# A change to a kernel

A Trainium2 kernel in raw Bass. Each change is traced through the code before it is run; then its result is given, and at the end why.

## The inputs

From the reference program:

~~~python
D_MODEL = 1024
BATCH = 1
SEQ = 256
DEPTH = 2
CHUNK = 64
Q_BLOCK = 128
D_MIX = D_MODEL
N_GROUPS = 4
GROUP_WIDTH = D_MIX // N_GROUPS
HEAD_DIM = 64
GROUP_HEADS = GROUP_WIDTH // HEAD_DIM
MLA_Q_LORA = D_MODEL // 4
MLA_KV_LORA = D_MODEL // 8
MLA_NOPE = HEAD_DIM
MLA_ROPE = HEAD_DIM // 2
MLA_V = HEAD_DIM
ROPE_BASE = 10000.0
DIFF_QK = HEAD_DIM // 2
IDX_HEADS = 8
IDX_DIM = 32
TOPK_MAX = 256
CONV_WIDTH = 3
NUM_BUCKETS = 32
MAX_DISTANCE = 128
N_BIAS_HEADS = 2 * GROUP_HEADS + GROUP_HEADS
NORM_EPS = 1e-6
NEG = -1e30
IN_COLS = sum(w for _, w in IN_SPLITS)
GRID_W = 64
CTX_LEN = 256
WIN_H = 8
WIN_W = 16
HD_A = 64
H_A = D_MODEL // 2 // HD_A
H_B = 4
DV_B = D_MODEL // 2 // H_B
DK_B = DV_B // 2
MLSTM_CHUNK = 64
HD_C = 128
H_C = D_MODEL // HD_C
KV_C = max(H_C // 4, 1)
ROPE_THETA = 10000.0
N_EXPERTS = 16
EXP_PER_GROUP = N_EXPERTS // N_GROUPS
TOP_K = 2
D_FF_EXPERT = D_MODEL // 2
N_EVEN = (DEPTH + 1) // 2
N_ODD = DEPTH // 2
D_MIX_2 = H_A * HD_A + H_B * DV_B
def setup_inputs(seed=0):
    out = dict(first_inputs(seed))
    for name, value in second_inputs(seed + 1).items():
        if name != "x":
            out[name + "_2"] = value
    return out
def setup_inputs(seed=0):
    import zlib
    import numpy as np
    out = dict(_drawn_inputs(seed))
    spreads = {}
    factors = {'mla_qa_g': 4.393,
     'mla_kva_g': 2.927,
     'na_q_norm_g_2': 4.927,
     'na_k_norm_g_2': 8.0,
     'na_rpb_2': 64.0,
     'gqa_q_norm_g_2': 8.0,
     'gqa_k_norm_g_2': 7.853}
    for name, (base, spread) in spreads.items():
        noise = np.random.default_rng([zlib.crc32(name.encode()), seed]).standard_normal(out[name].shape)
        drawn = base * np.exp(spread * noise) if base else spread * noise
        out[name] = __import__('jax').numpy.asarray(drawn.astype(out[name].dtype))
    for name, factor in factors.items():
        out[name] = (out[name] * factor).astype(out[name].dtype)
    return out
~~~

## The kernel

This version passes the check below. Parts that the changes do not touch are left out, as marked.

~~~python
import math
from contextlib import ExitStack
import numpy as np
import concourse.bass as bass
from concourse import mybir
F32 = mybir.dt.float32
ALU = mybir.AluOpType
ACT = mybir.ActivationFunctionType
AX = mybir.AxisListType.X
P = 128
D = 1024
KC = D // P
S = 256
T2 = 2 * S
NB = S // P
DEPTH = 2
# ... lines 17 to 26 left out
LAMBDA_INIT = [0.8 - 0.6 * math.exp(-0.3 * l) for l in range(DEPTH)]
# ... lines 28 to 32 left out
EXPERTS = 16
# ... lines 34 to 57 left out
ADA_ROWS = DEPTH * 6 * KC
# ... lines 59 to 65 left out
def constants():
    t = np.zeros((P, CONST_W), np.float32)
# ... lines 68 to 75 left out
    r1 = np.zeros((P, P))
# ... lines 77 to 82 left out
    r2 = np.zeros((P, P))
# ... lines 84 to 92 left out
    put("chunk", np.concatenate([diag, np.zeros((P, P)), diag], 1))
# ... lines 94 to 109 left out
    large = me + (np.log(nf / np.float32(me)) / np.float32(math.log(MAXDIST / me)) * np.float32(nb - me)).astype(np.int32)
# ... lines 111 to 113 left out
    window = np.zeros((32, GRID, P), np.float32)
# ... lines 115 to 121 left out
def build(nc, dr, const_d, window_d, out_d, bias_d, xrow_d, yrow_d):
    with ExitStack() as ctx:
        def sb(name, shape):
            return ctx.enter_context(nc.sbuf_tensor(name, shape, F32))
        def sem(name):
            return ctx.enter_context(nc.semaphore(name))
# ... lines 128 to 136 left out
        mod = sb("mod", [P, DEPTH, 6 * KC, 2])
        gain = sb("gain", [P, DEPTH, 2, 2, KC])
        na_gq = sb("na_gq", [P, 1])
        lam_in = sb("lam_in", [P, DEPTH * 4 * 32])
        lam_prod = sb("lam_prod", [P, DEPTH * 2 * 32])
        lam_sum = sb("lam_sum", [P, DEPTH * 2])
        lam_exp = sb("lam_exp", [P, DEPTH * 2])
        neg_lam = sb("neg_lam", [P, DEPTH])
# ... lines 145 to 151 left out
        sub_g = sb("sub_g", [P, DEPTH])
# ... lines 153 to 221 left out
        hacc = t3(4, 512)
        t3 = phase()
        t3(4 * T2 * 3 + NAH * 6 * GRID + 2 * T2 + 4 * T2 + 4 * 4 * 129)
        g_raw = t3(4, 16)
        g_abs, g_soft = t3(4, 16), t3(4, 16)
        g_in, g_lf = t3(4, 36), t3(4, 36)
        row_store = sb("row_store", [36, 5, T2])
        i_row, f_row, s_row, c_row, m_row = (row_store[:, k, :] for k in range(5))
        col = t3(4, 2, 36)
        qk_t = t3(4, T2)
        wgt = t3(4, T2)
        den = sb("den", [P, 2, 2])
        t4 = phase()
        gq_t = t4(8, S)
        gk_t = t4(2, T2)
        gv = t4(4, S)
        g_sq = t4(2, T2)
        raw = t4(2, T2)
        rsin = t4(2, T2)
        yo_t = t4(8, S)
        t5 = phase()
        h_tok = t5(4, D)
        y_two = t5(4, D)
        x_rows = t5(D)
        xg_t = t5(KC, P)
        silu_t, act_s = t5(FF), t5(FF)
        act_t = t5(4, P)
        y_rows = t5(D)
        score, sel, pick, work = (t5(4, EXPERTS) for _ in range(4))
        spread = t5(4, EXPERTS)
        row_f = t5(2, 4)
        part = t5(2, 4)
        most = t5(1)
        count = t5(EXPERTS)
        pair = t5(16, 6)
        group = t5(4, 4)
        gpick = t5(4, 4)
        top = t5(4)
        top2 = t5(4)
        out_tok = arena[:, 0:NB * D].rearrange("p (b d) -> p b d", b=NB)
        row_of = ctx.enter_context(nc.sbuf_tensor("row_of", [P, 2, 4], mybir.dt.uint32))
        most_i = ctx.enter_context(nc.sbuf_tensor("most_i", [P, 1], mybir.dt.int32))
        zeros = h_t[:, 3 * D:4 * D]
        FAM = ("proj", "score", "turn", "outp")
        bank = {f: [ctx.enter_context(nc.psum_tensor(f"ps_{f}{i}", [P, 512], F32)) for i in range(2)] for f in FAM}
        filled = {f: sem(f"{f}_filled") for f in FAM}
        drained = {f: sem(f"{f}_drained") for f in FAM}
        ring_loaded = [sem(f"ring_loaded{i}") for i in range(RING)]
        setup_loaded = sem("setup_loaded")
        bias_row_stored = sem("bias_row_stored")
        bias_loaded = sem("bias_loaded")
        window_loaded = sem("window_loaded")
        out_stored = sem("out_stored")
        vector_step = sem("vector_step")
        scalar_step = sem("scalar_step")
        x_ready = sem("x_ready")
        sq_ready = sem("sq_ready")
        xn_ready = sem("xn_ready")
        h_ready = sem("h_ready")
        rep_ready = sem("rep_ready")
        lora_sq_ready = sem("lora_sq_ready")
        lora_ready = sem("lora_ready")
        krot_ready = sem("krot_ready")
        qrot_ready = sem("qrot_ready")
        relu_used = sem("relu_used")
        unsel_ready = sem("unsel_ready")
        bias1_ready = sem("bias1_ready")
        rel_row_ready = sem("rel_row_ready")
        max_ready = sem("max_ready")
        probs_scaled = sem("probs_scaled")
        y_ready = sem("y_ready")
        ada_used = sem("ada_used")
        o_sq_ready = sem("o_sq_ready")
        lam_ready = sem("lam_ready")
        lam_exped = sem("lam_exped")
        cond_ready = sem("cond_ready")
        mod_ready = sem("mod_ready")
        near_ready = sem("near_ready")
        head_sq_ready = sem("head_sq_ready")
        head_ready = sem("head_ready")
        gate_abs_ready = sem("gate_abs_ready")
        gate_soft_ready = sem("gate_soft_ready")
        gate_ready = sem("gate_ready")
        scan_ready = sem("scan_ready")
        wgt_ready = sem("wgt_ready")
        wgt_masked = sem("wgt_masked")
        chosen_ready = sem("chosen_ready")
        row_ready = sem("row_ready")
        zeros_ready = sem("zeros_ready")
        zeroed = sem("zeroed")
        scattered = sem("scattered")
        x_loaded = sem("x_loaded")
# ... lines 314 to 322 stand in the diff
        def slot_view(buf, k, n, base=0):
            return ring[:, buf, base:base + k * n].rearrange("p (k n) -> p k n", k=k)
        def add(*parts):
            stream.append(parts)
        PROJ1 = [("a_cq", 256), ("a_ckv", 160), ("c_kidx", 40), ("c_qidx", 256), ("b_q", 256), ("b_k", 256),
                 ("b_v", 256), ("a_gate", 256), "uq", "ukv", ("b_gate", 256), ("c_q", 256), ("c_k", 256),
                 ("c_v", 256), ("c_gate", 256), ("d_b", 256), ("d_c", 256), ("d_h", 256), ("d_gate", 256)]
        for l in range(DEPTH):
            for item in PROJ1:
                if item == "uq":
                    w = dr["mla_w_uq"][l].rearrange("(k p) (h c) -> p k h c", p=P, h=HEADS)
                    add(*[((k * 256, HEADS, NOPE), w[:, k, :, 0:NOPE]) for k in range(2)],
                        *[((512 + k * P, HEADS, ROPE), w[:, k, :, NOPE:NOPE + ROPE]) for k in range(2)])
                elif item == "ukv":
                    w = dr["mla_w_ukv"][l].rearrange("p (h c) -> p h c", h=HEADS)
                    add(((0, HEADS, NOPE), w[:, :, 0:NOPE]), ((256, HEADS, NOPE), w[:, :, NOPE:2 * NOPE]))
                else:
                    add(((0, KC, item[1]), k_cols(dr["w_in"][l], COLS[item[0]], item[1])))
            for c in range(4):
                add(((0, KC, 256), k_cols(dr["w_out"][l], 256 * c, 256)))
        for l in range(DEPTH):
            for c in range(24):
                add(((0, KC, 256), k_cols(dr["ada_w_2"][l], 256 * c, 256)))
        ew = dr["even_w_in_2"][0]
        for c0, n in ([(256 * c, 256) for c in range(6)] + [(3072, 16)] + [(1536 + 256 * c, 256) for c in range(6)]):
            add(((0, KC, n), k_cols(ew, c0, n)))
        for c in range(4):
            add(((0, KC, 256), k_cols(dr["even_w_out_2"][0], 256 * c, 256)))
        MOE = ["moe", "moe"]
        stream.append(MOE[0])
        for c in range(6):
            add(((0, KC, 256), k_cols(dr["odd_w_in_2"][0], 256 * c, 256)))
        for c in range(4):
            add(((0, KC, 256), k_cols(dr["odd_w_out_2"][0], 256 * c, 256)))
        stream.append(MOE[1])
        first_slot, landed, level, n = [], {}, [0] * RING, 0
        for e in stream:
            first_slot.append(n)
# ... lines 361 to 372 left out
        TILES = [T2 // P, S // P]
# ... lines 374 to 406 left out
        block = ctx.enter_context(nc.Block())
        @block.tensor
        def _(pe):
# ... lines 410 to 417 left out
            def weights():
# ... lines 419 to 430 left out
            def feature_major(h, n, t0=0):
                buf = weights()
# ... lines 433 to 445 left out
            def token_major(h, blocks):
                buf = weights()
# ... lines 448 to 520 left out
            for l in range(DEPTH):
# ... lines 522 to 524 left out
                buf = weights()
# ... lines 526 to 532 left out
                buf = weights()
# ... lines 534 to 574 left out
                buf = weights()
# ... lines 576 to 585 left out
                buf = weights()
# ... lines 587 to 650 left out
                for _ in range(4):
                    buf = weights()
# ... lines 653 to 662 left out
            for l in range(DEPTH):
                b = claim("outp")
                for c in range(24):
                    buf = weights()
# ... lines 667 to 694 left out
            for c in range(8):
                if c % 2 == 0:
                    w = slot_view(weights(), KC, 256)
# ... lines 698 to 708 left out
            w = slot_view(weights(), KC, 16)
# ... lines 710 to 808 left out
            for _ in range(4):
                w = slot_view(weights(), KC, 256)
# ... lines 811 to 815 left out
            def experts(l):
# ... lines 817 to 867 left out
                    hidden(e, "proj", 0)
                def act_turned(e):
                    pe.wait_ge(drained["score"], s0 + 1 + 2 * e)
                    b = bank["score"][(s0 + 1) % 2]
                    for j in range(4):
                        last = pe.transpose(b[:, j * P:(j + 1) * P], act_s[:, j * P:(j + 1) * P], ident)
                    last.then_inc(filled["score"], 1)
                def output(e):
                    pe.wait_ge(drained["score"], s0 + 2 + 2 * e)
                    for q in range(2):
                        w = weights_of(e, 4 + q)
                        pe.wait_ge(drained["outp"], o0 + q - 1 + 2 * e)
                        chain(bank["outp"][(o0 + q) % 2][:, :], [(act_t[:, k, :], w[:, k, :]) for k in range(4)]
                              ).then_inc(filled["outp"], 1)
                for f in FAM:
                    got(f, m[f])
                rows_turned(0)
                gate(0)
                hidden(0, "score", 2)
                rows_turned(1)
                with pe.Fori(1, EXPERTS - 1) as e:
                    gate(e)
                    act_turned(e - 1)
                    hidden(e, "score", 2)
                    rows_turned(e + 1)
                    output(e - 1)
                e = EXPERTS - 1
                gate(e)
                act_turned(e - 1)
                hidden(e, "score", 2)
                output(e - 1)
                act_turned(e)
                output(e)
                use["proj"] += EXPERTS
                for f in ("score", "turn", "outp"):
                    use[f] += 2 * EXPERTS
                slot[0] += RING * EXPERTS
                for f in FAM:
                    got(f, use[f])
                pe.wait_ge(row_ready, l + 1)
                more = (TILES[l] - 1) * EXPERTS
                with pe.If(pe.value_load(most_i[0:1, 0:1], min_val=0, max_val=n) > P):
                    wv = [slot_view((n0 + c) % RING, 4, FF) for c in range(RING)]
                    def tile(i, first=False):
                        pe.wait_ge(of_weights[l], 96 + 96 * i)
                        pe.wait_ge(of_x[l], 16 + 16 * i)
                        for q in range(2):
                            for j in range(4):
                                last = pe.transpose(bank["turn"][q][:, j * P:(j + 1) * P],
                                                    x_rows[:, (4 * q + j) * P:(4 * q + j + 1) * P], ident)
                        last.then_inc(of_pe[l], 1)
                        pe.wait_ge(of_dve[l], 1 + 3 * i)
                        for f, c in (("proj", 0), ("score", 2)):
                            last = chain(bank[f][0][:, :], [(xg_t[:, k, :], wv[c + k // 4][:, k % 4, :]) for k in range(KC)])
                        last.then_inc(of_pe[l], 1)
                        pe.wait_ge(of_dve[l], 2 + 3 * i)
                        for j in range(4):
                            last = pe.transpose(bank["score"][1][:, j * P:(j + 1) * P], act_s[:, j * P:(j + 1) * P], ident)
                        last.then_inc(of_pe[l], 1)
                        pe.wait_ge(of_dve[l], 3 + 3 * i)
                        if not first:
                            pe.wait_ge(of_act[l], 2 * i)
                        for q in range(2):
                            last = chain(bank["outp"][q][:, :], [(act_t[:, k, :], wv[4 + q][:, k, :]) for k in range(4)])
                        last.then_inc(of_pe[l], 1)
                    tile(0, True)
                    with pe.Fori(1, more) as i:
                        tile(i)
                for t in range(n // P):
                    pe.wait_ge(mixed, 4 * l + t + 1)
                    for c in range(0, KC, 4):
                        b = claim("turn")
                        for j in range(4):
                            last = pe.transpose(b[:, j * P:(j + 1) * P], h_tok[:, t, (c + j) * P:(c + j + 1) * P], ident)
                        last.then_inc(filled["turn"], 1)
                mark["moe_done", l] = use["turn"]
            mark["x_even"] = use["outp"]
            experts(0)
            norm(h2, T2)
            mixer_input()
            for c in range(6):
                if c < 4:
                    feature_major(h2, S, S)
                else:
                    if c == 4:
                        w = slot_view(weights(), KC, 256)
# ... lines 954 to 980 left out
            for _ in range(4):
                w = slot_view(weights(), KC, 256)
# ... lines 983 to 998 left out
        def _(act):
# ... lines 1000 to 1006 left out
            def step(ins):
                steps[0] += 1
                ins.then_inc(scalar_step, 1)
                act.wait_ge(scalar_step, steps[0])
# ... lines 1011 to 1048 left out
            for l in range(DEPTH):
# ... lines 1050 to 1103 left out
            squares(h1, S, S, (drained["outp"], mark["x", DEPTH]))
# ... lines 1105 to 1200 left out
                act.wait_ge(drained["turn"], mark["hturn", h])
                head_square(ym_t[:, h, :], head_sq)
                head_root(8 + h, P)
            def experts(l, wait):
                n = T2 if l == 0 else S
                h = h_t[:, 0:KC * n].rearrange("p (c t) -> p c t", c=KC)
                squares(h, T2 - n, n, wait)
                rms_root(n)
                shift(h, l, 1, n)
                evac(score[:, 0:n // P, :], ACT.Sigmoid, n // P * EXPERTS)
                for t in range(n // P):
                    for c in range(0, D, 512):
                        evac(h_tok[:, t, c:c + 512])
                m = moe[l]
                p0, s0, o0 = m["proj"], m["score"], m["outp"]
                stored0 = 16 * EXPERTS * l
                def silu(e, first=False):
                    act.wait_ge(filled["proj"], p0 + 1 + e)
                    if not first:
                        act.wait_ge(drained["score"], s0 - 1 + 2 * e)
                    act.activation(silu_t, bank["proj"][p0 % 2][:, :], ACT.Silu).then_inc(drained["proj"], 1)
                def rows_out(e, first=False):
                    if not first:
                        act.wait_ge(y_stored, stored0 + 16 * e)
                    for q in range(2):
                        act.wait_ge(filled["outp"], o0 + q + 1 + 2 * e)
                        act.activation(y_rows[:, q * 512:(q + 1) * 512], bank["outp"][(o0 + q) % 2][:, :], ACT.Copy
                                       ).then_inc(drained["outp"], 1)
                    act.wait_ge(drained["outp"], o0 + 2 + 2 * e)
                    act.dma_start(tile_of(yrow_d, e), y_rows).then_inc(y_stored, 16)
                silu(0, True)
                silu(1)
                rows_out(0, True)
                with act.Fori(2, EXPERTS) as e:
                    silu(e)
                    rows_out(e - 1)
                rows_out(EXPERTS - 1)
                use["proj"] += EXPERTS
                use["score"] += 2 * EXPERTS + 1
                act.wait_ge(row_ready, l + 1)
                more = (TILES[l] - 1) * EXPERTS
                with act.If(act.value_load(most_i[0:1, 0:1], min_val=0, max_val=n) > P):
                    act.wait_ge(y_stored, stored0 + 16 * EXPERTS)
                    def tile(i, first=False):
                        act.wait_ge(of_pe[l], 2 + 4 * i)
                        act.activation(silu_t, bank["proj"][0][:, :], ACT.Silu).then_inc(of_act[l], 1)
                        act.wait_ge(of_pe[l], 4 + 4 * i)
                        if not first:
                            act.wait_ge(of_stored[l], 16 * i)
                        act.activation(y_rows[:, 0:512], bank["outp"][0][:, :], ACT.Copy)
                        act.activation(y_rows[:, 512:D], bank["outp"][1][:, :], ACT.Copy).then_inc(of_act[l], 1)
                        act.wait_ge(of_act[l], 2 + 2 * i)
                        act.dma_start(tile_of(yrow_d, EXPERTS + i), y_rows).then_inc(of_stored[l], 16)
                    tile(0, True)
                    with act.Fori(1, more) as i:
                        tile(i)
            experts(0, (drained["outp"], mark["x_even"]))
            squares(h2, 0, T2, (drained["turn"], mark["moe_done", 0]))
            rms_root(T2)
            shift(h2, 1, 0, T2)
            for c in range(6):
                b = take("proj")
                if c >= 2:
                    act.wait_ge(head_ready, 12 + c - 1)
                head_square(b[:, :], g_sq)
                row = ROW["gqa_q" if c < 4 else "gqa_k"]
                act.activation(raw[:, c % 2, :], b[:, :], ACT.Identity, scale=vec[:, row:row + 1]
                               ).then_inc(drained["proj"], 1)
                head_root(12 + c, P, c >= 4)
            for t in (0, 2):
                evac(gv[:, t:t + 2, :])
            for _ in range(16):
                softmax([(0, T2)])
            experts(1, (drained["outp"], mark["x_odd"]))
        @block.vector
        def _(dve):
            use = {f: 0 for f in FAM}
            steps = [0]
            def take(f):
                k = use[f]
                use[f] += 1
                dve.wait_ge(filled[f], k + 1)
                return bank[f][k % 2]
            def step(ins):
                steps[0] += 1
                ins.then_inc(vector_step, 1)
                dve.wait_ge(vector_step, steps[0])
# ... lines 1288 to 1304 left out
            for l in range(DEPTH):
                step(dve.tensor_scalar(sub_g[:, l:l + 1], col_of("subln", l), 1.0 - LAMBDA_INIT[l], None, ALU.mult))
            lv = lam_in[:, :].rearrange("p (m t d) -> p m t d", m=2 * DEPTH, t=2)
# ... lines 1308 to 1316 left out
            for l in range(DEPTH):
# ... lines 1318 to 1368 left out
            for l in range(DEPTH):
# ... lines 1370 to 1423 left out
                if l == 0:
                    dve.wait_ge(zeroed, 16)
# ... lines 1426 to 1453 left out
            for l in range(DEPTH):
# ... lines 1455 to 1573 left out
            def experts(l):
# ... lines 1575 to 1579 left out
                sc, se, pk, wk = (t[:, 0:nb, :] for t in (score, sel, pick, work))
                g4 = lambda t: t.rearrange("p b (g e) -> p (b g) e", g=4)
                step(dve.tensor_tensor(se, sc, router_b[:, :].unsqueeze(1).to_broadcast([P, nb, EXPERTS]), ALU.add))
                ps = pair[:, 0:4 * nb, :]
                sg = g4(se)
                dve.tensor_tensor(ps[:, :, 0:3], sg[:, :, 0:3], sg[:, :, 1:4], ALU.add)
                dve.tensor_tensor(ps[:, :, 3:5], sg[:, :, 0:2], sg[:, :, 2:4], ALU.add)
                step(dve.tensor_tensor(ps[:, :, 5:6], sg[:, :, 0:1], sg[:, :, 3:4], ALU.add))
                gr, gp = group[:, 0:nb, :], gpick[:, 0:nb, :]
                step(dve.tensor_reduce(gr.rearrange("p b g -> p (b g)"), ps, AX, ALU.max))
                tp, tq = top[:, 0:nb], top2[:, 0:nb]
                rank = cst("rank")
                def first_largest(src, out, w):
                    bc = lambda t: t.unsqueeze(2).to_broadcast([P, nb, w])
                    rk = rank[:, EXPERTS - w:EXPERTS].unsqueeze(1).to_broadcast([P, nb, w])
                    step(dve.tensor_reduce(tp, src, AX, ALU.max))
                    step(dve.tensor_tensor(out, src, bc(tp), ALU.is_equal))
                    step(dve.tensor_tensor(out, out, rk, ALU.mult))
                    step(dve.tensor_reduce(tp, out, AX, ALU.max))
                    step(dve.tensor_tensor(out, out, bc(tp), ALU.is_equal))
                first_largest(gr, gp, 4)
                gb = gp.rearrange("p b g -> p (b g)").unsqueeze(2).to_broadcast([P, 4 * nb, 4])
                step(dve.tensor_tensor(g4(wk), g4(se), gb, ALU.mult))
                step(dve.tensor_scalar(gp, gp, -1.0, 1e30, ALU.add, ALU.mult))
                step(dve.tensor_tensor(g4(wk), g4(wk), gb, ALU.add))
                first_largest(wk, pk, EXPERTS)
                step(dve.scalar_tensor_tensor(out=wk, in0=pk, scalar=GONE, in1=wk, op0=ALU.mult, op1=ALU.add))
                first_largest(wk, se, EXPERTS)
                sp = spread[:, 0:nb, :]
                dve.tensor_tensor(sp, pk, se, ALU.add).then_inc(chosen_ready, 1)
                one, two = part[:, 0, 0:nb], part[:, 1, 0:nb]
                step(dve.tensor_tensor(wk, pk, sc, ALU.mult))
                step(dve.tensor_reduce(one, wk, AX, ALU.add))
                step(dve.tensor_tensor(wk, se, sc, ALU.mult))
                step(dve.tensor_reduce(two, wk, AX, ALU.add))
                step(dve.tensor_tensor(tp, one, two, ALU.add))
                step(dve.reciprocal(tq, tp))
                step(dve.tensor_tensor(part[:, :, 0:nb], part[:, :, 0:nb], tq.unsqueeze(1).to_broadcast([P, 2, nb]), ALU.mult))
                m = moe[l]
# ... lines 1619 to 1625 stand in the diff
                step(dve.tensor_tensor(wk, wk, b[:, 0:nb * EXPERTS].rearrange("p (b e) -> p b e", b=nb), ALU.add))
                step(dve.tensor_reduce(most, count, AX, ALU.max))
                rw = spread[:, 0:nb, :]
                step(dve.tensor_tensor(rw, wk, cst("base").unsqueeze(1).to_broadcast([P, nb, EXPERTS]), ALU.add))
                for s in range(1, TILES[l]):
                    step(dve.tensor_scalar(sc, wk, float(s * P), float(FIRST - P), ALU.is_ge, ALU.mult))
                    step(dve.tensor_tensor(rw, rw, sc, ALU.add))
                wk = rw
                step(dve.tensor_tensor(pk, pk, wk, ALU.mult))
                step(dve.tensor_reduce(row_f[:, 0, 0:nb], pk, AX, ALU.add))
                step(dve.tensor_tensor(se, se, wk, ALU.mult))
                dve.tensor_reduce(row_f[:, 1, 0:nb], se, AX, ALU.add).then_inc(drained["score"], 1)
                dve.wait_ge(drained["score"], s0)
                step(dve.tensor_copy(most_i[:, :], most))
                dve.tensor_copy(row_of[:, :, 0:nb], row_f[:, :, 0:nb]).then_inc(row_ready, 1)
                def rows_in(e):
                    for q in range(2):
                        dve.wait_ge(filled["turn"], t0 + q + 1 + 2 * e)
                        dve.tensor_copy(xg_t[:, 4 * q:4 * q + 4, :].rearrange("p c t -> p (c t)"),
                                        bank["turn"][(t0 + q) % 2][:, :]).then_inc(drained["turn"], 1)
                def product(e):
                    dve.wait_ge(drained["proj"], p0 + 1 + e)
                    dve.wait_ge(filled["score"], s0 + 1 + 2 * e)
                    dve.tensor_tensor(act_s, silu_t, bank["score"][s0 % 2][:, :], ALU.mult).then_inc(drained["score"], 1)
                def product_turned(e):
                    dve.wait_ge(filled["score"], s0 + 2 + 2 * e)
                    dve.tensor_copy(act_t.rearrange("p c t -> p (c t)"), bank["score"][(s0 + 1) % 2][:, :]
                                    ).then_inc(drained["score"], 1)
                rows_in(0)
                product(0)
                rows_in(1)
                with dve.Fori(1, EXPERTS - 1) as e:
                    product_turned(e - 1)
                    product(e)
                    rows_in(e + 1)
                e = EXPERTS - 1
                product_turned(e - 1)
                product(e)
                product_turned(e)
                use["proj"] += EXPERTS
                for f in ("score", "turn", "outp"):
                    use[f] += 2 * EXPERTS
                more = (TILES[l] - 1) * EXPERTS
                with dve.If(dve.value_load(most_i[0:1, 0:1], min_val=0, max_val=n) > P):
                    with dve.Fori(0, more) as i:
                        dve.wait_ge(of_pe[l], 1 + 4 * i)
                        dve.tensor_copy(xg_t[:, 0:4, :].rearrange("p c t -> p (c t)"), bank["turn"][0][:, :])
                        dve.tensor_copy(xg_t[:, 4:8, :].rearrange("p c t -> p (c t)"), bank["turn"][1][:, :]
                                        ).then_inc(of_dve[l], 1)
                        dve.wait_ge(of_pe[l], 2 + 4 * i)
                        dve.wait_ge(of_act[l], 1 + 2 * i)
                        dve.tensor_tensor(act_s, silu_t, bank["score"][0][:, :], ALU.mult).then_inc(of_dve[l], 1)
                        dve.wait_ge(of_pe[l], 3 + 4 * i)
                        dve.tensor_copy(act_t.rearrange("p c t -> p (c t)"), bank["score"][1][:, :]
                                        ).then_inc(of_dve[l], 1)
                for t in range(nb):
                    dve.wait_ge(gathered[t], 32 * l + 32)
                    step(dve.tensor_scalar(h_tok[:, t, :], h_tok[:, t, :], part[:, 0, t:t + 1], None, ALU.mult))
                    dve.scalar_tensor_tensor(out=h_tok[:, t, :], in0=y_two[:, t, :], scalar=part[:, 1, t:t + 1],
                                             in1=h_tok[:, t, :], op0=ALU.mult, op1=ALU.add).then_inc(mixed, 1)
                for t in range(nb):
                    lo = T2 - n + t * P
                    s = 1 if lo < S else 0
                    for c in range(0, KC, 4):
                        b = take("turn")
                        for j in range(4):
                            ins = dve.scalar_tensor_tensor(out=x_t[:, c + j, lo:lo + P], in0=b[:, j * P:(j + 1) * P],
                                                           scalar=mod[:, l, 5 * KC + c + j, s:s + 1],
                                                           in1=x_t[:, c + j, lo:lo + P], op0=ALU.mult, op1=ALU.add)
                        ins.then_inc(drained["turn"], 1)
            experts(0)
            normalise(h2, T2)
            cos2 = cst("cos2").unsqueeze(1).to_broadcast([P, 2, S])
            sin2 = cst("sin2").unsqueeze(1).to_broadcast([P, 2, S])
            for c in range(6):
                dve.wait_ge(drained["proj"], mark["raw", c])
                b = take("outp")
                r = raw[:, c % 2, :]
                rs = rsin[:, c % 2, :]
                if c < 4:
                    two_v = lambda t: t.rearrange("p (a b) -> p a b", a=2)
                    dve.tensor_tensor(two_v(rs), two_v(b[:, :]), sin2, ALU.mult).then_inc(drained["outp"], 1)
                    dve.wait_ge(drained["outp"], use["outp"])
                    step(dve.tensor_tensor(two_v(r), two_v(r), cos2, ALU.mult))
                    step(dve.tensor_tensor(r, r, rs, ALU.add))
# ... lines 1711 to 1722 left out
                    units.append(([(0, T2)], 1, 4, lambda b, h=h, t=t: dve.tensor_copy(
                        yo_t[:, h, t * P:(t + 1) * P], b[:, 0:P]), None))
            attention(units)
            for c in range(0, KC, 2):
                b = take("outp")
                for j in range(2):
                    ins = dve.scalar_tensor_tensor(out=x_t[:, c + j, S:T2], in0=b[:, j * S:(j + 1) * S],
                                                   scalar=mod[:, 1, 2 * KC + c + j, 0:1], in1=x_t[:, c + j, S:T2],
                                                   op0=ALU.mult, op1=ALU.add)
                ins.then_inc(drained["outp"], 1)
            experts(1)
            for t in range(NB):
                for c in range(0, KC, 4):
                    turn_copy(out_tok[:, t, c * P:(c + 4) * P])
        @block.gpsimd
        def _(pool):
            pool.memset(zeros, 0.0).then_inc(zeros_ready, 1)
            pool.wait_ge(zeros_ready, 1)
            first = xrow_d[0:FIRST, :].rearrange("(e r) d -> r e d", e=EXPERTS)
            pool.dma_start(first, zeros.unsqueeze(1).to_broadcast([P, EXPERTS, D])).then_inc(zeroed, 16)
            pool.wait_ge(drained["proj"], 1)
            pool.dma_start(bias_d, rel_row).then_inc(bias_row_stored, 16)
            pool.wait_ge(bias_row_stored, 16)
            rows = bass.AP(bias_d.tensor, 0, [[1, P], [3 * P, 12], [1, S]])
            pool.dma_start(shifted.rearrange("p (h k) -> p h k", h=12), rows).then_inc(bias_loaded, 16)
            for l in range(DEPTH):
                for i, (dst, n, lo) in enumerate(((kr_w, 160, P), (ki_w, 40, 0))):
                    m = l * 23 + 1 + i
                    pool.wait_ge(ring_loaded[m % RING], landed[m])
                    src = slot_view(m % RING, KC, n)[:, :, lo:lo + 32].unsqueeze(2).to_broadcast([P, KC, 4, 32])
                    pool.tensor_copy(dst.rearrange("p k (r c) -> p k r c", r=4), src).then_inc(rep_ready, 1)
            pool.wait_ge(x_ready, 1)
            pool.dma_start(window, window_d.rearrange("d (c q) -> d c q", c=GRID)).then_inc(window_loaded, 16)
            pool.wait_ge(zeroed, 16)
            for l in range(DEPTH):
                n = T2 if l == 0 else S
                nb, more = n // P, (TILES[l] - 1) * EXPERTS
                m = moe[l]
# ... lines 1761 to 1771 stand in the diff
                                                h_tok[:, t, :], None).then_inc(scattered, 16)
                pool.wait_ge(scattered, 32 * (4 * l + nb))
                pool.dma_start(x_rows, tile_of(xrow_d, 0)).then_inc(x_loaded, 16)
                with pool.Fori(1, EXPERTS) as e:
                    pool.wait_ge(filled["turn"], m["turn"] + 2 * e)
                    pool.dma_start(x_rows, tile_of(xrow_d, e)).then_inc(x_loaded, 16)
                with pool.If(pool.value_load(most_i[0:1, 0:1], min_val=0, max_val=n) > P):
                    pool.wait_ge(filled["turn"], m["turn"] + 2 * EXPERTS)
                    pool.dma_start(x_rows, tile_of(xrow_d, EXPERTS)).then_inc(of_x[l], 16)
                    with pool.Fori(1, more) as i:
                        pool.wait_ge(of_pe[l], 4 * i)
                        pool.dma_start(x_rows, tile_of(xrow_d, EXPERTS + i)).then_inc(of_x[l], 16)
                    pool.wait_ge(of_stored[l], 16 * more)
                pool.wait_ge(y_stored, 16 * EXPERTS * (l + 1))
                def gather(rows):
                    for t in range(nb):
                        for c, dst in enumerate((h_tok, y_two)):
                            pool.indirect_dma_start(dst[:, t, :], None, rows,
                                                    bass.IndirectOffsetOnAxis(ap=row_of[:, c, t:t + 1], axis=0)
                                                    ).then_inc(gathered[t], 16)
                with pool.If(pool.value_load(most_i[0:1, 0:1], min_val=0, max_val=n) > P):
                    gather(yrow_d[0:TILES[l] * FIRST, :])
                with pool.If(pool.value_load(most_i[0:1, 0:1], min_val=0, max_val=n) <= P):
                    gather(yrow_d[0:FIRST, :])
        @block.sync
        def _(sp):
            def load(buf, part):
                (base, k, n), src = part
                sp.dma_start(slot_view(buf, k, n, base), src).then_inc(ring_loaded[buf], 16)
            def free(n, e=None):
                if n < RING:
                    return
                v = slot_end[n - RING]
                sp.wait_ge(v[0], v[1])
            moe_l = 0
            for entry, n in zip(stream, first_slot):
                if entry != "moe":
                    free(n)
                    for part in entry:
                        load(n % RING, part)
                    continue
                l, m = moe_l, moe[moe_l]
                moe_l += 1
                def expert_load(c, e, done):
                    w = dr[("exp_w1_2", "exp_w3_2", "exp_w2_2")[c // 2]][l]
                    w = w[bass.ds(e, 1)].rearrange("e (k p) n -> p (e k) n", p=P)
                    q = c % 2
                    src = w[:, 4 * q:4 * q + 4, :] if c < 4 else w[:, :, q * FF:(q + 1) * FF]
                    r = (n + c) % RING
                    sp.dma_start(slot_view(r, 4, FF), src).then_inc(done or ring_loaded[r], 16)
                def next_load(c, e):
                    f, v, per = m["ends"][c]
                    sp.wait_ge(filled[f], v - per + per * e)
                    expert_load(c, e, None)
                for c in range(4):
                    free(n + c)
                    expert_load(c, 0, None)
                for c in range(4):
                    next_load(c, 1)
                for c in (4, 5):
                    free(n + c)
                    expert_load(c, 0, None)
                with sp.Fori(2, EXPERTS) as e:
                    for c in range(4):
                        next_load(c, e)
                    for c in (4, 5):
                        next_load(c, e - 1)
                for c in (4, 5):
                    next_load(c, EXPERTS - 1)
                sp.wait_ge(row_ready, l + 1)
                more = (TILES[l] - 1) * EXPERTS
                with sp.If(sp.value_load(most_i[0:1, 0:1], min_val=0, max_val=T2 if l == 0 else S) > P):
                    sp.wait_ge(filled["outp"], m["outp"] + 2 * EXPERTS)
                    for s in range(TILES[l] - 1):
                        if s == 0:
                            for c in range(RING):
                                expert_load(c, 0, of_weights[l])
                        with sp.Fori(1 if s == 0 else 0, EXPERTS) as e:
                            sp.wait_ge(of_pe[l], 4 * EXPERTS * s + 4 * e)
                            for c in range(RING):
                                expert_load(c, e, of_weights[l])
                    sp.wait_ge(of_pe[l], 4 * more)
            sp.wait_ge(drained["turn"], mark["out"])
            sp.dma_start(out_d.rearrange("o (b p) d -> (o p) b d", p=P), out_tok).then_inc(out_stored, 16)
            sp.wait_ge(out_stored, 16)
def kernel(**inputs):
    import concourse.bacc as bacc
    from concourse.bass_utils import run_bass_kernel_spmd as run
    nc = bacc.Bacc("TRN2", target_bir_lowering=False, num_devices=1)
    table, window = constants()
    arrays = {f"in_{n}": np.ascontiguousarray(inputs[n]) for n in INPUTS}
    arrays["const_table"] = table
    arrays["const_window"] = window
    aps = {k: nc.dram_tensor(k, a.shape, mybir.dt.from_np(a.dtype), kind="ExternalInput").ap()
           for k, a in arrays.items()}
    out = nc.dram_tensor("out_0", (1, S, D), F32, kind="ExternalOutput").ap()
    bias = nc.dram_tensor("bias_rows", (12, 3 * P), F32, kind="Internal").ap()
    rows = [nc.dram_tensor(n, (EXPERTS * T2, D), F32, kind="Internal").ap() for n in ("expert_in", "expert_out")]
    build(nc, {n: aps[f"in_{n}"] for n in INPUTS}, aps["const_table"], aps["const_window"], out, bias, *rows)
    r = run(nc, [arrays], core_ids=[0])
    return r.results[0]["out_0"]
~~~

## The check

Each version is built for the chip and then run in the instruction-level simulator with its race detector on. The run must end, and the outputs must be finite and agree with the reference within bounds. A version can fail by a data race, a semaphore race, a deadlock, NaN or inf, wrong values, a read of memory that it has not written, or a refusal by the build. The simulator fills memory that was never written with NaN and refuses most reads of bytes that still belong to an earlier tile.

## Change 1, to the kernel above

~~~diff
--- before.py
+++ after.py
@@ -314,9 +314,9 @@
         y_stored = sem("y_stored")
         gathered = [sem(f"gathered{t}") for t in range(4)]
         mixed = sem("mixed")
-        of_zeroed, of_weights, of_x, of_pe, of_act, of_dve, of_stored = (
+        of_zeros, of_zeroed, of_weights, of_x, of_pe, of_act, of_dve, of_stored = (
             [sem(f"of_{n}{l}") for l in range(2)]
-            for n in ("zeroed", "weights", "x", "pe", "act", "dve", "stored"))
+            for n in ("zeros", "zeroed", "weights", "x", "pe", "act", "dve", "stored"))
         stream = []
         def k_cols(w, c0, n, k=KC):
             return w.rearrange("(k p) n -> p k n", p=P)[:, :, c0:c0 + n]
@@ -1619,7 +1619,7 @@
                 p0, s0, t0, o0 = m["proj"], m["score"], m["turn"], m["outp"]
                 b = take("score")
                 in_block = lambda t: b[:, (nb + t) * EXPERTS:(nb + t + 1) * EXPERTS]
-                step(dve.memset(wk[:, 0, :], 0.0))
+                step(dve.memset(wk[:, 0, :], 128.0))
                 for t in range(1, nb):
                     step(dve.tensor_tensor(wk[:, t, :], wk[:, t - 1, :], in_block(t - 1), ALU.add))
                 step(dve.tensor_tensor(count, wk[:, nb - 1, :], in_block(nb - 1), ALU.add))
@@ -1761,11 +1761,11 @@
                 pool.wait_ge(row_ready, l + 1)
                 pool.wait_ge(drained["proj"], mark["h_tok", l])
                 with pool.If(pool.value_load(most_i[0:1, 0:1], min_val=0, max_val=n) > P):
-                    pool.memset(y_two[:, 0, :], 0.0).then_inc(of_zeroed[l], 1)
-                    pool.wait_ge(of_zeroed[l], 1)
+                    pool.memset(y_two[:, 0, :], 0.0).then_inc(of_zeros[l], 1)
+                    pool.wait_ge(of_zeros[l], 1)
                     with pool.Fori(0, more) as i:
                         pool.dma_start(tile_of(xrow_d, EXPERTS + i), y_two[:, 0, :]).then_inc(of_zeroed[l], 16)
-                    pool.wait_ge(of_zeroed[l], 1 + 16 * more)
+                    pool.wait_ge(of_zeroed[l], 16 * more)
                 for t in range(nb):
                     for c in range(2):
                         pool.indirect_dma_start(xrow_d, bass.IndirectOffsetOnAxis(ap=row_of[:, c, t:t + 1], axis=0),
~~~

### Trace

1. Hunks in order.
   - Semaphores: a list `of_zeros` of two is added. Eight names are unpacked from eight strings in the same order, so `of_zeroed` through `of_stored` keep their meaning.
   - DVE routing: `wk[:, 0, :]` starts at 128.0 instead of 0.0.
   - Pool overflow block: the memset of `y_two[:, 0, :]` increments `of_zeros[l]` by 1. The zeroing DMAs alone increment `of_zeroed[l]`, with final wait `16 * more`.

2. Is a semaphore still mixed? `of_zeros[l]` gets one increment and the wait asks 1. `of_zeroed[l]` starts at 0 and gets 16 per trip: 48 trips give 768 for l=0, 16 give 256 for l=1. Only the totals are awaited. The Trainium skill (DMA) wants a dedicated semaphore, 0 at first use, awaited in multiples of 16; this now holds. Two more semaphores sit below the 256 on the core, of which some are reserved, from the printed declarations.

3. What does 128 do? `wk[:, t, :]` chains from `wk[:, t - 1, :]`, so every block prefix grows by 128, and so does `count`. Hence `most` is at least 128 plus a positive count, and every `most_i > P` branch is taken in both layers. Does the row map stay consistent? For position 128 the `is_ge` loop adds `FIRST - P` once, moving the row to the second band of expert tiles, offset 0. Position 256 in layer 0 adds it twice. No token uses the first band.

4. Can positions leave the tables? Layer 0 has four tiles per expert, so up to 384 tokens fit one expert. Layer 1 has two, so 128 of 256 fit; `max_val=n` has the same limit. Two choices of 16 average 64 and 32 tokens. A very skewed router in layer 1 would break this; the counts cannot be formed from the printed lines. This stays a residual risk.

5. Who writes the rows read? The first band was zeroed by `pool.dma_start(first, ...)`, awaited by `pool.wait_ge(zeroed, 16)`; no scatter touches it, so it yields finite zeros. Overflow tiles 16 to 63 (16 to 31 for l=1) are zeroed, awaited, then scattered into. `scattered` reaches 128, then 192, matching `32 * (4 * l + nb)`. The last row bound is 64·128 = 8192 = `EXPERTS * T2`.

6. Is the early memset of `y_two` safe? It follows `row_ready` and `drained["proj"]` at the `h_tok` mark, after the attention phase's values were consumed into x. The later gather overwrites it only after the zeroing total is met.

7. PE overflow, i=0, 1, 47. `of_weights` asks 96, 192, 4608: six loads of 16 per tile. SP loads tile 1 only after `of_pe` 4, and tile 47 (s=2, e=15) after 128+60 = 188, so no later load fills an earlier count. `of_x` asks 16, 32, 768; Pool reloads `x_rows` after `of_pe[l] >= 4 * i`, when the previous tile is finished. Ring reuse begins after all outputs fill, and ends with `sp.wait_ge(of_pe[l], 4 * more)`.

8. Banks and shared tiles. "turn" is rewritten for tile i after `of_dve` 3i, past both copies. "proj" bank 0 is read by silu before `of_act` 1+2i, which DVE awaits before the product; PE awaits that product. "score" banks 0 and 1 are released by `of_dve` 2+3i and 3+3i. "outp" waits `of_act` 2i. `silu_t` is rewritten after `of_pe` 2+4i, which needs `of_dve` 1+3i, past the old product. `y_rows` waits `of_stored` 16i; tile 0 waits all `y_stored`. `xg_t`, `act_s` and `act_t` follow `of_pe`. Entry rests partly on `got`, whose lines are left out.

9. Does a cycle exist? Pool's first overflow load needs all 32 "turn" fills; PE produces them in the ordinary pass. PE tile 0 then needs SP's weights, released by filled "outp" and `row_ready`. ACT enters after its own stores. Pool waits `of_stored` 768 before gathering, and ACT supplies it. No cycle appears.

10. After overflow, the gather takes `yrow_d[0:TILES[l] * FIRST, :]`, every tile of it stored. `gathered` receives 32 per block per layer. PE's next "outp" use lies behind `mixed`, so behind the last ACT read.

11. No certain fault emerges. The forced branch computes the same sums through other rows. The riskiest access is the zeroing from `y_two`, closed by `pool.wait_ge(of_zeroed[l], 16 * more)`. An expert with over 128 tokens in layer 1 remains possible but unlikely. The forecast is a pass.

Verdict before the run: it passes the check (chance of passing: 77 in 100).

### Result

The version failed with a data race.

~~~text
RaceCondition: Single-core race (core 0)
WRITE(most_i) without proper synchronization with prior op READ(most_i) which is Pool_sequencer instruction #582, but this WRITE is only synchronized with Pool_sequencer instructions through #580.
Prior Instruction I-8348 :  PL TensorLoad out=[R[Pool_tmp_load_most_i_8347]] in=[dt.int32@most_i_set:[[1, 1], [1, 1]]] 
Current Instruction I-8043 : DVE TensorCopy wait:S[score_drained]>=138 out=[dt.int32@most_i_set:[[1, 128], [1, 1]]] in=[dt.float32@arena_set+13136:[[20600, 128], [1, 1]]]  update:S[vector_step]++1
~~~

## Trying a fix

The message orders a layer 1 write, `tensor_copy(most_i[:, :], most)` on DVE, against Pool's `TensorLoad` #582; DVE is synchronised with Pool only through #580. Pool evaluates `pool.value_load` again for the `<= P` branch, after the `> P` branch. In layer 0 the start value 128.0 makes `most_i > P`, so `gather` is issued in the first branch. DVE's waits on `gathered[t]` cover that gather and whatever preceded it, not the later load. With `<= P` taken, both loads preceded the gather, which hid the slip. A repair can place the last Pool read of `most_i` before either gather. One load used by both comparisons does so on both paths; swapping the branches would only move the race. Other printed readers of `most_i` have later signals reaching DVE.

~~~diff
--- before.py
+++ after.py
@@ -1790,7 +1790,8 @@
                                                     bass.IndirectOffsetOnAxis(ap=row_of[:, c, t:t + 1], axis=0)
                                                     ).then_inc(gathered[t], 16)
-                with pool.If(pool.value_load(most_i[0:1, 0:1], min_val=0, max_val=n) > P):
+                peak = pool.value_load(most_i[0:1, 0:1], min_val=0, max_val=n)
+                with pool.If(peak > P):
                     gather(yrow_d[0:TILES[l] * FIRST, :])
-                with pool.If(pool.value_load(most_i[0:1, 0:1], min_val=0, max_val=n) <= P):
+                with pool.If(peak <= P):
                     gather(yrow_d[0:FIRST, :])
         @block.sync
~~~

The only load for the two gather branches now precedes the gathers, whose completions DVE awaits before layer 1 rewrites `most_i`, whichever branch runs. Semaphore totals stay the same. One register value must live across the first branch, which is a small build risk. The failed run did not reach layer 1's overflow: an expert with over 128 tokens there, or a race hidden behind this one, could still fail. A pass is likelier. Chance of passing: 82 in 100.

The patched version passed the check.

The run confirms that the race on `most_i` is gone and that one loaded value can serve both comparisons; layer 1's overflow also ran to its end. The patched version was not run on a chip. The patch cures the fault: on either path Pool's last load now comes before the gathers that DVE awaits. It gives up no overlap and no part of the change, and the printed code shows no other place to mend.

## Why change 1 failed

The message supplies the deciding rule: a write must be ordered after every prior read of the same word, a read for a branch that is not taken included. Before the change, likely with `most` at most 128, the gathers followed Pool's last read, so `gathered` covered it.

Here only the checker objects: both layers' values exceed 128, so `<= P` is false whichever is read. On a chip this is not run.

The trace in hindsight. Step 10 stopped at the taken gather and never visited the `<= P` statement after it. Step 3 had already found that every `> P` branch is taken, yet step 11 treated the effect as only different rows. The forecast left out that the read for a branch not taken still needs an order.

Listing the readers of `most_i` against the layer-1 write would have shown a single word reused by both layers, with `gathered` as DVE's only printed wait on a Pool signal between its two writes, and set too early to cover Pool's final read.

The counts in steps 2, 5 and 7 hold on recount: 768 and 256, 128 and 192, 4608, 188. Step 4's possible overflow of an expert in layer 1 did not show: the patched version, which leaves that routing as it was, passed.

To carry over. When a change can alter which arm of a run-time branch is taken, check on each path that every read of the condition word is ordered before its next write, directly or through other engines, including the read for the arm not taken.
